# A change to a kernel

A Trainium2 kernel in Tile. Each change is traced through the code before it is run; then its result is given, and at the end why.

## The inputs

From the reference program:

~~~python
D_MODEL = 1024
BATCH = 1
SEQ = 128
DEPTH = 2
DEC_BATCH = 1
DEC_SEQ = 512
PAST_LEN = 128
GRID_W = 64
EPS = 1e-6
CHUNK = 64
SHORT_CONV = 3
N_EVEN = (DEPTH + 1) // 2
N_ODD = DEPTH // 2
HY_W = D_MODEL // 2
HY_ORDER = 2
HY_EMB = 33
HY_BANDS = (HY_EMB - 1) // 2
HY_FILTER_HIDDEN = 64
HY_TARGET = 1e-2
HY_FAST = 0.3
HY_SLOW = 1.5
M_HEADS = 4
M_DH = (D_MODEL // 2) // M_HEADS
M_W = M_HEADS * M_DH
EV_CONV = 3 * HY_W + 2 * M_W
EV_PROJ = EV_CONV + 2 * M_W + 4 * M_HEADS
EV_OUT_IN = HY_W + M_W
SSD_INNER = 2 * D_MODEL
SSD_HEADDIM = 64
SSD_HEADS = SSD_INNER // SSD_HEADDIM
SSD_GROUPS = 8
SSD_HPG = SSD_HEADS // SSD_GROUPS
SSD_STATE = 128
SSD_CONV_DIM = SSD_INNER + 2 * SSD_GROUPS * SSD_STATE
OD_PROJ = SSD_INNER + SSD_CONV_DIM + 2 * SSD_HEADS
FFN_HIDDEN = -(-8 * D_MODEL // (3 * 256)) * 256
kernel_name = "hybrid_hyena_mlstm_ssd_prefix_diffusion_step"
~~~

The reference program's inputs, by name, type and shape:

~~~text
x_prompt: float32 [1, 128, 1024]
x_sample: float32 [1, 512, 1024]
state_mlstm_C: float32 [1, 1, 2, 4, 128, 128]
state_mlstm_n: float32 [1, 1, 2, 4, 128]
state_mlstm_m: float32 [1, 1, 2, 4]
state_ssd: float32 [1, 1, 2, 32, 64, 128]
c: float32 [1, 1024]
c_ctx: float32 [1024]
mod_w: float32 [2, 1024, 6144]
mod_b: float32 [2, 6144]
norm1_g: float32 [2, 1024]
norm2_g: float32 [2, 1024]
ffn_w1: float32 [2, 1024, 2816]
ffn_w3: float32 [2, 1024, 2816]
ffn_w2: float32 [2, 2816, 1024]
final_g: float32 [1024]
ev_in_w: float32 [1, 1024, 3600]
ev_conv_w: float32 [1, 3, 2560]
ev_conv_b: float32 [1, 2560]
hy_w1: float32 [1, 33, 64]
hy_b1: float32 [1, 64]
hy_w2: float32 [1, 64, 64]
hy_b2: float32 [1, 64]
hy_w3: float32 [1, 64, 2048]
hy_freq: float32 [1, 64]
hy_bias: float32 [1, 2, 512]
m_gate_b: float32 [1, 16]
m_norm_g: float32 [1, 512]
ev_out_w: float32 [1, 1024, 1024]
od_in_w: float32 [1, 1024, 6208]
od_conv_w: float32 [1, 3, 4096]
od_conv_b: float32 [1, 4096]
ssd_dt_bias: float32 [1, 2, 32]
ssd_A_log: float32 [1, 2, 32]
ssd_D: float32 [1, 32]
ssd_norm_g: float32 [1, 2048]
od_out_w: float32 [1, 2048, 1024]
~~~

## The kernel

This version passes the check below. Parts that the changes do not touch are left out, as marked.

~~~python
from contextlib import nullcontext
import numpy as np
import concourse.bass as bass
import concourse.tile as tile
from concourse import mybir
F32 = mybir.dt.float32
F32R = mybir.dt.float32r
BF16 = mybir.dt.bfloat16
AF = mybir.ActivationFunctionType
ALU = mybir.AluOpType
T = 640
NC = 128
# ... lines 13 to 26 left out
KT = 2
# ... lines 28 to 35 left out
NR = 8
PS = dict(mm=4, aux=3, md=1)
# ... lines 38 to 68 left out
def layout(P):
    P = {k: np.asarray(v) for k, v in P.items()}
# ... lines 71 to 81 left out
    modb = np.repeat(P["mod_b"].reshape(2, 6, 8, 128).transpose(3, 0, 1, 2)[..., None], 2, -1)
    g = np.stack([P["norm1_g"][0], P["norm2_g"][0], P["norm1_g"][1], P["norm2_g"][1], P["final_g"]])
    ng = np.repeat(g.reshape(5, 8, 128).transpose(2, 0, 1)[..., None], 2, -1)
# ... lines 85 to 131 left out
def even_layout(P, A, ng, modb):
# ... lines 133 to 148 left out
    A["cst"] = np.concatenate([v.reshape(128, -1) for v in (
        np.eye(128, dtype=np.float32), ng, modb, gb, cols(P["m_norm_g"][0]), cw, hyb)], 1)
# ... lines 151 to 155 left out
    fl = [hy_feats(512, i) for i in lat]
    fc = [hy_feats(128, i) for i in ctx]
    A["hya"] = np.concatenate([P["hy_w1"][0]] + [a for a, _ in fl + fc], 1)
    tc = np.concatenate([b.reshape(-1, 128) for _, b in fl + fc], 0)
# ... lines 160 to 237 left out
class Kern:
    def __init__(self, tc, I, O):
        self.tc, self.nc, self.I, self.O = tc, tc.nc, I, O
    def build(self):
        tc = self.tc
        with tc.tile_pool(name="const", bufs=1) as cp, \
             tc.tile_pool(name="w", bufs=1) as wp, \
             tc.tile_pool(name="hbuf", bufs=1) as hp, \
             tc.tile_pool(name="tmp", bufs=1) as tp, \
             tc.tile_pool(name="dram", bufs=1, space=bass.MemoryType.DRAM) as dp:
            self.cp, self.wp, self.hp, self.tp, self.dp = cp, wp, hp, tp, dp
            self.modA, self.bg, self.rp, self.flip, self.mid = {}, [], None, True, False
# ... lines 250 to 252 left out
            with self.psum("f", mm=3, aux=3, md=0):
                self.ffn(0, lambda d: self.ev_out(1, [d], "ab"))
            with self.psum("o", mm=3, aux=3, md=2):
                last = self.odd()
            with self.psum("g", mm=3, aux=3, md=0):
# ... lines 258 to 265 left out
            self.k, self.pool = k, k.tc.tile_pool(name="ps" + name, bufs=1, space=bass.MemoryType.PSUM,
                                                  reuse_waits="tile")
# ... lines 268 to 271 left out
    def tick(self, n=1):
        for _ in range(n):
# ... lines 274 to 277 left out
                except StopIteration:
                    self.bg.pop(0)
    def settle(self):
        while self.bg and self.open:
            self.tick()
    def even(self):
        nc, tc, I = self.nc, self.tc, self.I
        right = dict(bufs=1, side="right", reuse_waits="tile")
        cvp = tc.tile_pool(name="cv", bufs=1, reuse_waits="tile")
        self.cv = cvp.__enter__()
        with tc.tile_pool(name="mat", **right) as matp:
            with tc.tile_pool(name="qkv", **right) as vp:
                with self.psum("s", **PS), tc.tile_pool(name="filt", **right) as fp:
# ... lines 291 to 297 stand in the diff
                    with tc.manual_schedule(engines={mybir.EngineType.PE}):
                        for c in START:
                            if c == "g":
                                get(0), get(8)
                            else:
                                next(gens[c])
                    h2 = self.h2
                    self.filter_loads(fp, self.mu[:, 0:1])
                    self.load_mats(matp, self.hL[LM].bitcast(F32)[:, 0:1])
                    self.filt = self.filter(fp, h2)
                    self.bg.append(self.mod(0, (2, 3, 4, 5), fp, 4, self.mu[:, 0:1]))
                    self.conv_pads(self.cv, 1)
                    self.mid = True
                    self.mlstm_in(vp, get)
                    self.mid = False
                    for _ in self.filt:
# ... lines 314 to 316 left out
                with self.psum("m", **PM), tc.tile_pool(name="ml", **right) as mp:
# ... lines 318 to 321 left out
            with self.psum("h", fw=4, iv=3, md=1), tc.tile_pool(name="hy", **right) as yp:
# ... lines 323 to 330 left out
                for i, step in enumerate(HS.split()):
                    if i == MD:
                        self.bg.append(self.mod(1, HM, yp, 2))
# ... lines 334 to 336 left out
                    elif step[0] == "x":
                        self.yH, self.yL = [], []
                        self.y_tiles(range(4, 8))
                        for h in range(4):
                            self.split(self.k4[:, h], self.yH[h], self.yL[h])
# ... lines 342 to 346 left out
                    else:
                        o, half = int(step[1]), int(step[2])
                        if step[0] == "f":
                            Y[o, half] = self.hy_forward(yp, half, o)
                        else:
                            self.hy_inverse(yp, half, o, Y[o, half])
# ... lines 353 to 355 left out
                for d in range(4):
                    for s, e, q in ((0, 128, 0), (128, 640, 1)):
                        z = self.z[d][:, s + q:e + q]
                        self.split(z, self.yH[4 + d][:, s:e], self.yL[4 + d][:, s:e])
    def y_tiles(self, ds):
        for d in ds:
            self.yH.append(self.hb("H", d))
            self.yL.append(self.hb("L", d))
    def hyena_in(self, get, which, tag):
        for b in which:
# ... lines 366 to 372 left out
    def ev_out(self, part, ds, tag="mm"):
        i = 4 * part
        for d in ds:
            j = 32 + 4 * PAIRS.index(d) if part else 4 * d
            p = self.block(self.get, j, self.yH[i:i + 4], self.yL[i:i + 4], tag)
            self.residual(d, p, self.modA[0, 2])
# ... lines 379 to 386 left out
    def load_mats(self, p, after=None):
        nc, I = self.nc, self.I
        if after is not None:
            nc.gpsimd.tensor_copy(self.t(p, (128, 4096), "fwd")[:, 0:1], after)
# ... lines 391 to 397 left out
    def load_inv(self, p, m, after=None):
        nc, I = self.nc, self.I
        if after is not None:
            nc.gpsimd.tensor_copy(m[:, :, 0, 0:1], after.unsqueeze(1).to_broadcast([128, 8, 1]))
# ... lines 402 to 409 left out
    def split(self, src, h, lo, eng=None):
        self.nc.scalar.activation(h, src, AF.Copy)
        (eng or self.nc.vector).tensor_tensor(lo, src, h.bitcast(F32), op=ALU.subtract)
    def sine(self, a, b, ps, fr, fb):
        nc = self.nc
        magic = float(1.5 * 2 ** 23)
        nc.scalar.activation(a, ps, AF.Identity, scale=fr, bias=fb)
        nc.vector.tensor_scalar(b, a, float(1 / (2 * np.pi)), magic, op0=ALU.mult, op1=ALU.add)
        nc.vector.tensor_scalar(b, b, magic, None, op0=ALU.subtract)
        c1 = 6.28125
        c2 = float(np.float32(2 * np.pi - c1))
        nc.vector.scalar_tensor_tensor(a, b, -c1, a, op0=ALU.mult, op1=ALU.add)
        nc.vector.scalar_tensor_tensor(a, b, -c2, a, op0=ALU.mult, op1=ALU.add)
        nc.vector.tensor_scalar(a, a, 3.1415925, -3.1415925, op0=ALU.min, op1=ALU.max)
        nc.scalar.activation(a, a, AF.Sin)
    def filter_loads(self, p, after):
        nc = self.nc
        c = p.tile([128, 525], F32, name="hyc")
        nc.gpsimd.tensor_copy(c[:, 0:1], after)
        nc.sync.dma_start(c, self.I["hyc"])
        self.fl = dict(delta=c[:, 0:512], negt=c[:, 512:524], sgn=c[:, 524:525])
# ... lines 431 to 437 stand in the diff
            nc.vector.tensor_tensor(w[64:128, cs], r[64:128], w[64:128, cs].bitcast(F32), op=ALU.subtract)
        self.fl["hyw3"] = w
    def sines(self, p, a, b):
        nc = self.nc
        w2, hv = b[:, 0:64], b[:, 64:67]
        fb = p.tile([64, 2], F32, name="hyfb")
# ... lines 444 to 451 stand in the diff
            self.sine(u, v, ps[0:64, :], hv[:, 0:1], fb[:, 0:1])
            yield
        for i, (u, v) in enumerate(uv):
            ps = self.ps("aux")
            nc.tensor.matmul(ps[0:64, :], w2, u, start=True, stop=True)
            self.sine(u, v, ps[0:64, :], hv[:, 0:1], fb[:, 1:2])
            for c in (768, 1408, 1472):
                if c // 512 == i:
                    nc.vector.memset(u[:, c % 512:c % 512 + 1], 0.0)
            cs = slice(512 * i, 512 * i + 512)
            for j in range(2):
                nc.scalar.activation(h2[64 * j:64 * j + 64, cs], u, AF.Copy)
            nc.vector.tensor_tensor(h2l[0:64, cs], u, h2[0:64, cs].bitcast(F32), op=ALU.subtract)
            self.h2 = h2, h2l
            yield
    def filter(self, p, h2):
        nc, f_ = self.nc, self.fl
# ... lines 469 to 493 stand in the diff
                    for ut in range(2):
# ... lines 495 to 517 stand in the diff
                nc.tensor.matmul(o_, self.fwdc[:, 0, q], H[:, q], start=True, stop=False)
                nc.tensor.matmul(o_, self.fwdc[:, 0, q], L[:, q], start=False, stop=False)
                nc.tensor.matmul(o_, self.fwdc[:, 1, q], H[:, q], start=False, stop=True)
            st = self.t(p, (128, 2, 256), "kst", KT)
# ... lines 522 to 534 stand in the diff
                nc.scalar.activation(win[:, i], f_["delta"][:, 256 * half:256 * half + 256], AF.Exp,
                                     scale=f_["negt"][:, tcol[F]:tcol[F] + 1])
                w = j * 1024 + o * 512 + 256 * half
                o_, cs, ws = ps[:, 256 * i:256 * i + 256], slice(c0[F], c0[F] + 128), slice(w, w + 256)
                nc.tensor.matmul(o_, h2[0][:, cs], f_["hyw3"][:, ws], start=True, stop=False)
                nc.tensor.matmul(o_, h2[1][:, cs], f_["hyw3"][:, ws], start=False, stop=True)
            k = self.t(p, (128, 2, 256), f"kw{j}", 1)
            nc.vector.tensor_tensor(fl(k), ps, fl(win), op=ALU.mult)
            if first and j == 0:
                nc.scalar.activation(fl(acc), fl(k), AF.Abs)
            else:
# ... lines 546 to 555 stand in the diff
        nc.vector.tensor_tensor(acc[:, 0], acc[:, 0], acc[:, 1], op=ALU.add)
        for c in range(2):
            nc.tensor.matmul(ps[:, c:c + 1], acc[0:rows, 0, 128 * c:128 * c + 128], self.ones[0:rows, 0:1],
                             start=True, stop=True)
        v = self.hnorm[:, li, o]
        nc.vector.reciprocal(v[:, 2 * half:2 * half + 2], ps[:, 0:2])
    def shifts(self, pool, p, scale=1.0, bias=0.0):
        t = self.t(pool, (128, 2), "shifts", 4)
        self.nc.vector.tensor_scalar(t, p[1][:, 256:258], scale, bias, op0=ALU.mult, op1=ALU.add)
        return t
    def conv(self, p, y, w, raw=None):
        nc = self.nc
        U = self.U[self.nconv % len(self.U)]
        self.nconv += 1
        src = ((1, 0, p[0][:, 0:128]), (130, 128, p[0][:, 128:384]), (386, 384, p[1][:, 0:256]))
        for o, t, q in src:
            n = q.shape[-1]
            if raw is None:
                nc.scalar.activation(U[:, o:o + n], q, AF.Copy)
            else:
                nc.vector.tensor_tensor(U[:, o:o + n], q, self.rb[:, t:t + n], op=ALU.mult)
        if raw is not None:
# ... lines 578 to 583 left out
    def hy_forward(self, p, half, o):
        nc = self.nc
        fl = lambda v: v.rearrange("p a b -> p (a b)")
        pa, pd, pc = self.ps("fw"), self.ps("fw"), self.ps("fw")
        for ci in range(2):
            z = self.z[2 * half + ci]
            af = self.t(p, (128, 640), "fold", 1)
            nc.vector.tensor_tensor(af[:, 0:256], z[:, 129:385], z[:, 640:384:-1], op=ALU.add)
            nc.vector.tensor_tensor(af[:, 256:512], z[:, 129:385], z[:, 640:384:-1], op=ALU.subtract)
            nc.vector.tensor_tensor(af[:, 512:576], z[:, 0:64], z[:, 127:63:-1], op=ALU.add)
            nc.vector.tensor_tensor(af[:, 576:640], z[:, 0:64], z[:, 127:63:-1], op=ALU.subtract)
            for q in range(2):
                nc.tensor.transpose(pa[:, 256 * q + 128 * ci:256 * q + 128 * ci + 128],
                                    af[:, 128 * q:128 * q + 128], self.ident)
                nc.tensor.transpose(pd[:, 256 * q + 128 * ci:256 * q + 128 * ci + 128],
                                    af[:, 256 + 128 * q:384 + 128 * q], self.ident)
            nc.tensor.transpose(pc[:, 128 * ci:128 * ci + 128], af[:, 512:640], self.ident)
        aH, aL, dH, dL = [self.t(p, (128, 2, 256), f"ad{i}", 1, F32R) for i in range(4)]
        cH, cL = [self.t(p, (128, 256), f"adc{i}", 1, F32R) for i in range(2)]
        self.split(pa, fl(aH), fl(aL))
        self.split(pd, fl(dH), fl(dL))
        self.split(pc[:, 0:256], cH, cL)
        src = {"a": (aH, aL), "d": (dH, dL)}
        Y = {}
        for par in range(2):
            C, S = self.ps("fw"), self.ps("fw")
            for ps, q, (H, L) in ((C, 2 * par, src["ad"[par]]), (S, 2 * par + 1, src["da"[par]])):
                for f in range(2):
                    o_ = ps[:, 256 * f:256 * f + 256]
                    for tt in range(2):
                        mh, ml = (self.fwd[q, s][:, tt, 128 * f:128 * f + 128] for s in range(2))
                        nc.tensor.matmul(o_, mh, H[:, tt], start=tt == 0, stop=False)
                        nc.tensor.matmul(o_, mh, L[:, tt], start=False, stop=False)
                        nc.tensor.matmul(o_, ml, H[:, tt], start=False, stop=tt == 1)
            kC, kS = [self.t(p, (128, 512), f"hk{i}", 1) for i in range(2)]
            for k, q in ((kC, 2 * par), (kS, 2 * par + 1)):
                nc.sync.dma_start(k.rearrange("p (a b) -> p a b", a=2),
                                  self.kd[o, q][:, :, 256 * half:256 * half + 256])
            if half:
# ... lines 623 to 627 left out
        C = self.ps("fw")
        for q in range(2):
            o_ = C[:, 256 * q:256 * q + 256]
            nc.tensor.matmul(o_, self.fwdc[:, 0, q], cH, start=True, stop=False)
            nc.tensor.matmul(o_, self.fwdc[:, 0, q], cL, start=False, stop=False)
            nc.tensor.matmul(o_, self.fwdc[:, 1, q], cH, start=False, stop=True)
        kC, kS = [self.t(p, (128, 256), f"hkc{i}", 1) for i in range(2)]
        for k, q in ((kC, 0), (kS, 1)):
            nc.sync.dma_start(k, self.kdc[o, q][:, 256 * half:256 * half + 256])
        slots = [self.t(p, (128, 256), f"Yc{i}", 2, F32R) for i in range(4)]
# ... lines 638 to 640 left out
    def hy_inverse(self, p, half, o, Y):
        nc = self.nc
        for ci in range(2):
            ct = 2 * half + ci
# ... lines 645 to 650 left out
            for i, (ps, (H, L), q) in enumerate(terms):
                for f in range(2):
                    h, l = (v[:, 256 * f + 128 * ci:256 * f + 128 * ci + 128] for v in (H, L))
                    mh, ml = (self.inv[q, s][:, f] for s in range(2))
                    nc.tensor.matmul(ps[:, 0:258], h, mh, start=i < 2 and f == 0, stop=False)
                    nc.tensor.matmul(ps[:, 0:258], l, mh, start=False, stop=False)
# ... lines 657 to 659 left out
                    nc.tensor.matmul(ps[:, 0:258], h, ml, start=False, stop=i >= 2 and f == 1)
            Uc = self.ps("iv")
            for q, nm in enumerate(("re", "im")):
                H, L = Y[nm, 2]
                nc.tensor.matmul(Uc[:, 0:132], H[:, cs], self.invc[:, 0, q], start=q == 0, stop=False)
                nc.tensor.matmul(Uc[:, 0:132], L[:, cs], self.invc[:, 0, q], start=False, stop=False)
                nc.tensor.matmul(Uc[:, 0:132], H[:, cs], self.invc[:, 1, q], start=False, stop=q == 1)
            us = self.t(p, (128, 390), "us", 1)
            nc.scalar.activation(us[:, 0:258], U[:, 0:258], AF.Copy, scale=pv)
            nc.scalar.activation(us[:, 258:390], Uc[:, 0:132], AF.Copy, scale=pvc)
            y = self.t(p, (128, 641), "hyy", 1)
            stt, add, sub = nc.vector.scalar_tensor_tensor, ALU.add, ALU.subtract
            nc.gpsimd.memset(y[:, 128:129], 0.0)
            stt(y[:, 129:385], V[:, 1:257], pv, us[:, 1:257], op0=ALU.mult, op1=add)
            stt(y[:, 640:384:-1], V[:, 0:256], pv, us[:, 0:256], op0=ALU.mult, op1=sub)
            nc.gpsimd.tensor_tensor(y[:, 0:64], us[:, 259:323], us[:, 325:389], op=add)
            nc.gpsimd.tensor_tensor(y[:, 127:63:-1], us[:, 258:322], us[:, 324:388], op=sub)
            stt(z[:, 0:385], z[:, 0:385], self.hyb[:, o, ct:ct + 1], y[:, 0:385], op0=ALU.mult, op1=add)
            stt(z[:, 385:641], z[:, 385:641], self.hyb[:, o, ct:ct + 1], y[:, 385:641], op0=ALU.mult, op1=sub)
            nc.gpsimd.tensor_tensor(z, z, gate, op=ALU.mult)
    def spectral(self, p, C, S, kC, kS, n, fix, out):
# ... lines 681 to 690 left out
        nc.gpsimd.tensor_tensor(t1, t1, t2, op=ALU.subtract)
        self.split(t1, out[0], out[1])
        self.split(t3, out[2], out[3])
    def mlstm_in(self, p, get):
        nc, I = self.nc, self.I
# ... lines 696 to 727 left out
    def values(self, p):
        nc, I = self.nc, self.I
        self.v4 = [p.tile([128, 4, 129], F32, name=f"v4{c}") for c in range(5)]
        for half in range(2):
            w = [self.unit_split(I["wv"][half, ku]) for ku in range(2)]
            for t in range(5):
                ps = self.ps()[:, 0:256]
                ts = slice(128 * t, 128 * t + 128)
# ... lines 736 to 761 left out
        nc, I = self.nc, self.I
# ... lines 763 to 813 left out
        self.ml = M, MN, MP, UL, ends
    def mlstm_weights(self, p):
        nc, I = self.nc, self.I
# ... lines 817 to 835 left out
        self.ml = M, MN, MP, UL, sel, wa, em
    def mlstm(self, p):
        nc, I = self.nc, self.I
# ... lines 839 to 874 left out
        C = {}
# ... lines 876 to 880 left out
        for i, (d, c) in enumerate(seq):
            we = wa[:, d, 1, c]
            kw = self.t(p, (128, 4, 128), "r", NR)
# ... lines 884 to 886 left out
            for hp in range(2):
                ps = self.ps("aux")
                for j in range(2):
                    h = 2 * hp + j
                    o_ = ps[:, 129 * j:129 * j + 129]
# ... lines 892 to 915 left out
        for c in range(5):
# ... lines 917 to 945 left out
            for hp in range(2):
                den = self.t(p, (128, 2, 2), "den", 2)
                nums = {}
                for d in range(2):
                    ps = self.ps("aux")
                    for i in range(2):
                        h = 2 * hp + i
                        o_ = ps[:, 129 * i:129 * i + 129]
# ... lines 954 to 961 left out
                for i in range(2):
                    o_ = h_[:, 2 * hp + i]
# ... lines 964 to 971 left out
    def odd(self):
        nc, tc, I = self.nc, self.tc, self.I
# ... lines 974 to 978 left out
        with tc.tile_pool(name="yz", **right) as zp:
            self.zp, self.yz = zp, []
            acc = zp.tile([128, T], F32, name="sacc")
            ng = zp.tile([128, 16], F32, name="sng")
            nc.scalar.dma_start(ng, I["sng"])
            with tc.tile_pool(name="gate", **right) as self.gp:
                with tc.tile_pool(name="ssd", **right) as sp:
# ... lines 986 to 992 left out
    def od_out(self, acc, ng, gates):
        nc, tc, I = self.nc, self.tc, self.I
        right = dict(bufs=1, side="right", reuse_waits="tile")
        g1 = self.modA[1, 2]
        with tc.tile_pool(name="yk", **right) as kp, tc.tile_pool(name="nrmo", **right) as self.nq:
            yH, yL = [], []
            for k in range(12):
# ... lines 1000 to 1002 left out
                H, L = [self.t(kp, (128, T), f"h{x}{k}", 1, F32R) if k < 8 else self.hb(x, k - 4) for x in "HL"]
# ... lines 1004 to 1008 left out
            rs = self.rstd_from([acc], 1.0 / 2048)
# ... lines 1010 to 1012 left out
            for k in range(12, 16):
                H, L = [self.hb(x, k - 12) for x in "HL"]
# ... lines 1015 to 1037 left out
    def load_x(self, src, after=None):
# ... lines 1039 to 1042 left out
    def ssd(self, p, acc):
        nc, I = self.nc, self.I
        stt = nc.vector.scalar_tensor_tensor
        get = self.stream(I["odw"], NPL)
        fl = lambda v: v.rearrange("p a b -> p (a b)")
# ... lines 1048 to 1052 left out
        for n, shape in (("dtv", (128, 2)), ("sD", (128, 16)), ("onq", (128, 2)), ("onv", (128, 1)),
                         ("dmask", (128, 4)), ("gm", (128, 4))):
# ... lines 1055 to 1063 left out
        QT, VT = self.ssd_dt(p, k, pd)
        i0 = 8
        for g in range(8):
            if g % 4 == 0:
                LT, RV, R = self.ssd_rows(p, k, QT, VT, g // 4)
# ... lines 1069 to 1143 left out
        ps = self.ps("aux")
# ... lines 1145 to 1152 left out
        ps = self.ps("aux")
# ... lines 1154 to 1164 left out
    def ssd_rows(self, p, k, QT, VT, s):
        nc = self.nc
        LT = []
        RV = self.t(p, (128, T), "RV", 1, F32R)
        selq = self.t(p, (128, 2, 2, 128), "S0", 1, F32R)
        nc.gpsimd.dma_start(selq, self.I["selq"])
        for d in range(3):
            src, sel, on, out = (VT, k["selv"][:, s], k["onv"], RV)
            if d < 2:
                out = self.t(p, (128, T), f"LT{d}", 1, F32R)
                src, sel, on = QT, selq[:, s, d], k["onq"][:, d:d + 1]
# ... lines 1176 to 1189 left out
    def ssd_group(self, p, k, g, cv, LT, RV, R, idb, mkb):
        nc, I = self.nc, self.I
        stt = nc.vector.scalar_tensor_tensor
        fl = lambda v: v.rearrange("p a b -> p (a b)")
# ... lines 1194 to 1211 left out
        ts = lambda c: slice(off(c), off(c) + 128)
# ... lines 1213 to 1224 left out
        E, W, EA = {}, {}, {}
# ... lines 1226 to 1234 left out
        def state(d, c):
# ... lines 1236 to 1239 left out
            nc.tensor.matmul(ps, xB[c][:, 256:384], fl(xw), start=True, stop=True)
            if c == 0:
                new = self.t(p, (128, 4, 64), "xw", 2)
                nc.scalar.activation(fl(new), ps, AF.Copy)
                nc.sync.dma_start(self.O["sS"][g, d], fl(new))
# ... lines 1245 to 1251 left out
        def intra(c):
            ps = self.ps("aux")
            nc.tensor.matmul(ps[:, 0:128], BT[:, ts(c)], CT[:, ts(c)], start=True, stop=True)
# ... lines 1255 to 1262 left out
            nc.vector.tensor_tensor(yo, ps[:, 128:384].rearrange("p (b l) -> p b l", b=2), xT[:, :, ts(c)],
                                    op=ALU.add)
        def inter_decays(c):
            EA[c] = EA[c + 1] = self.t(p, (128, 2, 2, 256), "EA", 1)
            for d in range(2):
# ... lines 1268 to 1271 left out
                nc.scalar.activation(fl(EA[c][:, d]), ps, AF.Exp)
        def inter(c):
# ... lines 1274 to 1276 left out
            for d in range(2):
                for b in range(2):
                    nc.tensor.matmul(pi[:, 256 * d + 128 * b:256 * d + 128 * b + 128],
                                     S[d, c][:, 128 * b:128 * b + 128], CT[:, ts(c)], start=True, stop=True)
# ... lines 1281 to 1296 left out
    def ps(self, tag="mm"):
        if tag == "ab":
            self.flip = not self.flip
            tag = ("mm", "aux")[self.flip]
        return self.pp.tile([128, 512], F32, name=tag, tag=tag, bufs=self.psb[tag])
    def hb(self, x, k, n=T):
        return self.t(self.hp, (128, 644), f"h{x}{k}", 1, F32R)[:, 0:n]
    def t(self, pool, shape, tag, bufs=1, dt=F32):
        return pool.tile(list(shape), dt, name=tag, tag=tag, bufs=bufs)
    def consts(self, p):
        nc, cp, I = self.nc, self.cp, self.I
        cond = self.t(self.tp, (128, 256), "modev")
        nc.sync.dma_start(cond.rearrange("p (k c) -> p k c", k=8), I["cond"])
        self.ones = cp.tile([128, 128], F32, name="ones")
# ... lines 1311 to 1314 left out
        b = cp.tile([64, 67], F32, name="hyb")
# ... lines 1316 to 1319 left out
        cst = cp.tile([128, 493], F32, name="cst")
        nc.sync.dma_start(cst, I["cst"])
        self.ident = cst[:, 0:128]
        self.ng, self.modb, self.gateb, self.mng, self.evcw, self.hyb = (
# ... lines 1324 to 1330 left out
    def raw_unit(self, src, n=1024):
        r = self.t(self.wp, (128, 1024), "wraw", 4)[:, 0:n]
        self.nc.sync.dma_start(r, src)
        return r
    def mod_0(self, slots):
        nc = self.nc
        ms = {v: self.cp.tile([128, 8, 2], F32, name=f"mod0_{v}") for v in (0, 1)}
        self.modA[0, 0], self.modA[0, 1] = ms[0], ms[1]
        rs = []
        def load(n, gate=None):
            for _ in range(n):
                i = len(rs)
                p, tag, bufs = slots[i]
                r = self.t(p, (128, 1024), tag, bufs)
                if gate is not None and i < 15:
                    nc.gpsimd.tensor_copy(r[:, 0:1], gate)
                nc.sync.dma_start(r, self.I["mod0"][i // 8, 1 - i // 4 % 2, i % 4])
                rs.append(r)
        load(8)
        def turn(half, v, ps, ev):
            hs = slice(4 * half, 4 * half + 4)
            pt = self.ps()
            nc.tensor.transpose(pt[:, 0:128], ev, self.ident)
            nc.vector.tensor_tensor(ms[v][:, hs], pt[:, 0:128].rearrange("p (j c) -> p j c", j=4)[:, :, 0:2],
                                    self.modb[:, 0, v, hs], op=ALU.add)
            if v:
                nc.vector.scalar_tensor_tensor(ms[v][:, hs], ms[v][:, hs], 1.0, self.ng[:, 0, hs],
                                               op0=ALU.add, op1=ALU.mult)
        yield
        for half in range(2):
            if half:
                load(8, rs[G0][:, 0:1])
            last = None
            for v in (1, 0):
                ps = self.ps()
                for k in range(8):
                    r = rs[8 * half + 4 * (1 - v) + k // 2]
                    for j in range(4):
                        o = 512 * (k % 2) + 128 * j
                        nc.tensor.matmul(ps[32 * j:32 * j + 32, 0:128], self.scond[:, 32 * k:32 * k + 32],
                                         r[:, o:o + 128], start=k == 0, stop=k == 7)
                    if k % 2:
                        yield
                    if k == 1 and last:
                        turn(half, *last)
                        yield
                ev = self.t(self.tp, (128, 256), "modev", 1)[:, 0:128]
                nc.scalar.activation(ev, ps[:, 0:128], AF.Copy)
                last = v, ps, ev
            turn(half, *last)
            self.mu = r
# ... lines 1382 to 1399 stand in the diff
            ps = ps if k0 else self.ps("md")
            for k in reversed(range(k0, k1)):
                r = rs.pop()
                for j in range(4):
                    with self.tc.high_priority() if k < k1 - 1 or j else nullcontext():
                        nc.tensor.matmul(ps[32 * j:32 * j + 32, 0:256], self.scond[:, 32 * k:32 * k + 32],
                                         r[:, 256 * j:256 * j + 256], start=k == G - 1, stop=k == 8 - G)
            for j in range(i + 1, min(i + 1 + G, n)):
# ... lines 1408 to 1429 stand in the diff
        for i, d in enumerate(order):
            t = self.t(self.nq, (128, T), *sq[i > 0]) if i or sq[0] else self.t(self.rp, (128, T), "rb")
            nc.scalar.activation(t, self.x[d], AF.Square)
            if 0 < i < n:
                (add or nc.vector.tensor_tensor)(accs[0], accs[0], t, op=ALU.add)
            else:
                accs.append(t)
            yield
        self.rb = self.rstd_from(accs, 1.0 / 1024, bits, wide)
        yield
    def rstd_from(self, accs, scale, bits=False, wide=False):
        *_, rb = self.rstd_steps(accs, scale, bits, wide)
        return rb
    def rstd_steps(self, accs, scale, bits, wide=False):
        nc = self.nc
        tag = "md" if self.psb["md"] > 1 else "mm"
        pc = self.ps(tag)
        for b in range(5):
            for i, a in enumerate(accs):
# ... lines 1449 to 1460 left out
        parts_ = ((0, 320, 2), (320, T, 4)) if wide else ((0, T, 0),)
# ... lines 1462 to 1464 left out
        yield
        for s, e in GRP:
            b0, b1 = s // 128, e // 128
            out = self.ps(tag)
            nc.vector.tensor_tensor(dg[:, s:e].rearrange("p (b t) -> p b t", t=128),
                                    self.ident.unsqueeze(1).to_broadcast([128, b1 - b0, 128]),
# ... lines 1471 to 1474 left out
            for a, b, o in parts_:
                a, b = max(a, s), min(b, e)
                if a < b:
                    nc.scalar.activation(rb[:, a + o:b + o], out[:, a - s:b - s], AF.Copy)
        yield rb
# ... lines 1480 to 1488 left out
    def rsqrt_bits(self, out, ms, scale, t):
# ... lines 1490 to 1493 left out
        for _ in range(3):
# ... lines 1495 to 1497 left out
    def norm_0(self, more):
        nc = self.nc
        k4 = self.t(self.cv, (128, 4, T), "k4")
        sq = [k4[:, i] for i in range(4)] + [self.t(self.cv, (128, 641), "stage", 2)[:, 0:T] for _ in range(2)]
# ... lines 1502 to 1504 left out
        for i, (a, b) in enumerate(((0, 1), (2, 3), (4, 5), (0, 2), (6, 7), (4, 6), (0, 4))):
# ... lines 1506 to 1508 left out
        yield
# ... lines 1510 to 1512 left out
        yield
        A, sh = self.modA[0, 1], self.modA[0, 0]
        self.hH, self.hL = [], []
        for d in range(8):
            hH, hL = self.hb("H", d), self.hb("L", d)
            tt = self.t(self.cv, (128, 641), "stage", 2)[:, 0:T]
            for s, e, c in CLS:
                a, b = A[:, d, c:c + 1], sh[:, d, c:c + 1]
                if d in TP:
                    nc.scalar.activation(tt[:, s:e], self.x[d][:, s:e], AF.Identity, scale=a, bias=b)
                else:
                    nc.vector.tensor_scalar(tt[:, s:e], self.x[d][:, s:e], a, b, op0=ALU.mult, op1=ALU.add)
            nc.scalar.activation(hH, tt, AF.Copy)
            (nc.gpsimd if d in LP else nc.vector).tensor_tensor(hL, tt, hH.bitcast(F32), op=ALU.subtract)
            self.hH.append(hH)
            self.hL.append(hL)
            if d % 4 == 3:
                yield
    def unit_split(self, src, eng=None):
        r = self.raw_unit(src.rearrange("p k c -> p (k c)"))
        h, lo = [self.t(self.wp, (128, 1024), f"w{x}", 2, F32R) for x in ("hi", "lo")]
        self.split(r, h, lo, eng)
        return h, lo
    def stream(self, src, pool=0):
        nc = self.nc
        have = {}
        def get(i):
            u = i // 8
            if u not in have:
                if len(have) > 1:
                    del have[min(have)]
                have[u] = self.unit_split(src[u], nc.gpsimd if u < pool else None)
# ... lines 1545 to 1550 left out
    def blocks(self, get, which, rh, rl, ks=None):
        nc = self.nc
        n, T_ = len(rh), rh[0].shape[-1]
        P = [(self.ps(tag)[:, 0:384], self.ps(tag)[:, 0:T_ - 384]) for _, tag in which]
        for k0, k1 in ks or ((0, n),):
            for (i0, _), (pA, pB) in zip(which, P):
# ... lines 1557 to 1569 left out
    def ffn(self, l, last):
        nc = self.nc
        g2 = self.modA[l, 5]
        right = dict(bufs=1, side="right", reuse_waits="tile")
        with self.tc.tile_pool(name=f"hT{l}", **right) as hq, self.tc.tile_pool(name=f"fw{l}", **right) as wq:
            with self.tc.tile_pool(name=f"ffn{l}", **right) as fp:
# ... lines 1576 to 1587 left out
    def raw_h(self, p, A, sh):
# ... lines 1589 to 1592 left out
        for d in range(8):
            H, L = [self.hb(x, (d + 4) % 8, 642) for x in "HL"]
# ... lines 1595 to 1606 left out
    def norm_quads(self, hq, fp, A, sh, last):
        nc = self.nc
        X = {}
        N = 322
        vec, sub = nc.vector.tensor_tensor, ALU.subtract
        def parts_of(n, p, nms, tag):
            H, L = (self.t(p, (128, n), f"h{x}{tag}", 1, F32R) for x in "HL")
# ... lines 1614 to 1630 left out
        for k in range(4):
            b = []
            for d in (k, k + 4):
                tt = self.t(fp, (128, 2 * N), f"nt{k % 2}", 2)
# ... lines 1635 to 1652 left out
            late = k, b1, b2, P1
# ... lines 1654 to 1659 left out
    def run_units(self, l, p, wq, X, g):
        I = self.I
# ... lines 1662 to 1674 left out
        with self.tc.manual_schedule():
            for i, u in enumerate(units):
                prev = units[i - 1] if i else None
                nxt = units[i + 1] if i + 1 < len(units) else None
                late = nxt and not (u.hidden and nxt.hidden)
# ... lines 1680 to 1700 left out
    def last_parts(self, u):
        H, L = [self.hb(x, u.j - 18) for x in "HL"]
# ... lines 1703 to 1706 left out
    def hidden_parts(self, p, wq, units, i, U, T4, last):
# ... lines 1708 to 1710 left out
        N = 320
# ... lines 1712 to 1714 left out
        pool, sub, add = self.nc.gpsimd.tensor_tensor, ALU.subtract, ALU.add
# ... lines 1716 to 1718 left out
        tiles = {v.j: v for v in units if v.hidden}
# ... lines 1720 to 1839 left out
class Unit:
# ... lines 1841 to 1843 left out
        pool, tag, bufs = where
        h, lo = (self.k.t(pool, (128, 1024), "wg" if tag == "g" else "w" + x + tag, bufs, F32R) for x in ("hi", "lo"))
        return h[:, 0:2 * self.n], lo[:, 0:2 * self.n]
    def prep(self, step):
        k, n = self.k, self.n
        nc = k.nc
        vec, sub, copy = nc.vector.tensor_tensor, ALU.subtract, lambda o, v: nc.scalar.activation(o, v, AF.Copy)
# ... lines 1851 to 1890 left out
        self.k, self.p, self.src, self.X, self.e, self.g, self.W = k, p, src, U, e, g, {}
# ... lines 1892 to 1919 left out
class HiddenTile(Unit):
    hidden, n, N, K = True, 512, 322, 4
    def __init__(self, k, p, wq, src, X, j, first):
        self.k, self.p, self.src, self.X, self.j, self.first, self.W = k, p, src, X, j, first, {}
        g, f = (p, "g", WG), (wq, f"f{(j + 2) % 3}", 1)
        self.where = ((k.wp, "", 2),) + (((wq, "f2", 1), g) if j % 6 == 1 and j > 1 else (g, f))
    def tiles(self):
        N = self.N
# ... lines 1928 to 1930 left out
    def products_first(self):
        nc = self.k.nc
        vec, pool, add, mul = nc.vector.tensor_tensor, nc.gpsimd.tensor_tensor, ALU.add, ALU.mult
# ... lines 1934 to 1936 left out
        A, C, D = self.A, self.C, self.D
        E, F = [self.k.ps("ab")[:, 0:self.N] for _ in range(2)]
# ... lines 1939 to 1951 left out
        vec(self.u3, self.u3, F, op=add)
# ... lines 1953 to 1959 left out
        vec, pool, add, mul = nc.vector.tensor_tensor, nc.gpsimd.tensor_tensor, ALU.add, ALU.mult
# ... lines 1961 to 1985 left out
        stt, add, mul = nc.vector.scalar_tensor_tensor, ALU.add, ALU.mult
# ... lines 1987 to 1996 left out
def kernel(**inputs):
# ... lines 1998 to 2001 left out
    I = {k: nc.dram_tensor("in_" + k, v.shape, mybir.dt.from_np(v.dtype), kind="ExternalInput").ap()
# ... lines 2003 to 2008 left out
def unpack(R):
    y = R["y"].transpose(1, 0, 2).reshape(1024, T).T
    C = R["mC"].transpose(0, 2, 1, 3)[None, None]
# ... lines 2012 to 2014 left out
~~~

## The check

Each version is built for the chip and then run in the instruction-level simulator with its race detector on. The run must end, and the outputs must be finite and agree with the reference within bounds. A version can fail by a data race, a semaphore race, a deadlock, NaN or inf, wrong values, a read of memory that it has not written, or a refusal by the build. The simulator fills memory that was never written with NaN and refuses most reads of bytes that still belong to an earlier tile. Tile gives a tile its slot at its first write; tiles of one tag take their slots in the order in which the code first writes them, while other ready work may be reordered; a deadlock over slots is found when the kernel is built. The race detector takes semaphore waits and drains, with what follows from them, as order. Queue order serves between TensorE's matmuls and transposes, except in the row-tile case below; on another engine it does not order a compute instruction's write after an earlier compute instruction's read, whatever the distance. It also counts as data races, when nothing orders them, two engines on one PSUM bank and 32-partition quadrant, reads included; two matmuls from different row tiles of one tiling mode into one bank and quadrant; and two Pool instructions in which different Q7 cores both read or both write the same 16 partitions, the cores being counted from each operand's start partition. A wait on an engine's compute instruction covers its earlier compute instructions. Most reads of SBUF or PSUM bytes last written under another tensor's name are refused, padding included.

## Change 1, to the kernel above

~~~diff
--- before.py
+++ after.py
@@ -291,7 +291,7 @@
                     a, b, sq = self.consts(vp)
                     self.nq = vp
                     m = self.mod_0([(self.wp, t, 4 if t == "wraw" else 2) for t in WT] +
-                                   [(fp, "kb", 6)] * 6 + [(fp, "modr", 4)] * 3)
+                                   [(fp, "kf", 1)] + [(fp, "kb", 4)] * 4 + [(fp, "modr", 4)] * 4)
                     gens = dict(m=m, s=self.sines(fp, a, b), r=self.norm_0(sq))
                     next(m)
                     get = self.stream(I["evw"])
@@ -431,7 +431,7 @@
         w = p.tile([128, 2048], F32R, name="hyw3")
         for i in range(4):
             cs = slice(512 * i, 512 * i + 512)
-            r = self.t(p, (128, 512), ("kw0", "kw1", "ksum", "win")[i])
+            r = self.t(p, (128, 512), ("kw0", "kw1", "win", "win")[i], 1 + (i > 1))
             nc.gpsimd.tensor_copy(r[:, 0:1], after)
             nc.sync.dma_start(r, self.I["hyw3"][:, cs])
             nc.scalar.activation(w[:, cs], r, AF.Copy)
@@ -444,8 +444,8 @@
         nc.vector.tensor_scalar(fb, hv[:, 1:3], hv[:, 0:1], None, op0=ALU.mult)
         h2, h2l = (p.tile([128, 1536], F32R, name=n) for n in ("h2", "h2l"))
         nc.gpsimd.memset(h2l[64:128].bitcast(F32), 0.0)
-        uv = [[self.t(p, (64, 512), t, KT if t == "kst" else 1) for t in ts]
-              for ts in (("win", "kw0"), ("ksum", "kw1"), ("kst", "kst"))]
+        uv = [[self.t(p, (64, 512), t, 1 if t[:2] == "kw" else 2) for t in ts]
+              for ts in (("win", "kw0"), ("win", "kw1"), ("kst", "kst"))]
         for i, (u, v) in enumerate(uv):
             ps = self.ps("aux")
             nc.tensor.matmul(ps[0:64, :], a[:, 0:64], a[:, 64 + 512 * i:576 + 512 * i], start=True, stop=True)
@@ -469,25 +469,19 @@
         self.hnorm = self.cp.tile([128, 2, 2, 4], F32, name="hnorm")
         self.kd = self.dp.tile([2, 4, 128, 2, 512], F32, name="kd")
         self.kdc = self.dp.tile([2, 2, 128, 512], F32, name="kdc")
-        tt, pool, add, sub = nc.vector.tensor_tensor, nc.gpsimd.tensor_tensor, ALU.add, ALU.subtract
         fl = lambda v: v.rearrange("p a b -> p (a b)")
+        at = (0, 3, 2, 1)
         for o, half in [(o, h) for o in range(2) for h in range(2)]:
             acc = self.t(p, (128, 2, 256), "kacc", 1)
             parts_ = []
             for ut in range(2):
-                s, d = self.windowed(p, h2, o, half, [F * 256 + ut * 128 for F in range(4)],
-                                     [F * 2 + ut for F in range(4)], acc, ut == 0)
-                f = self.t(p, (128, 4, 256), "kb", 6)
-                pool(f[:, 0], s[:, 0], s[:, 1], op=add)
-                pool(f[:, 1], d[:, 0], d[:, 1], op=sub)
-                pool(f[:, 2], s[:, 0], s[:, 1], op=sub)
-                pool(f[:, 3], d[:, 0], d[:, 1], op=add)
-                H = self.t(p, (128, 4, 256), "kb", 6, F32R)
-                L = self.t(p, (128, 4, 256), "kb", 6, F32R)
-                self.split(fl(f), fl(H), fl(L))
-                parts_.append((H, L))
+                sd = self.windowed(p, h2, o, half, [F * 256 + ut * 128 for F in range(4)],
+                                   [F * 2 + ut for F in range(4)], acc, ut == 0)
+                f = self.t(p, (128, 4, 256), "kf", 1)
+                for i, op in enumerate((ALU.add, ALU.subtract)):
+                    nc.vector.tensor_tensor(f[:, 2 * i:2 * i + 2], sd[:, :, 0], sd[:, :, 1], op=op)
+                parts_.append(self.split_kb(p, f))
                 yield
-            self.hy_norm(acc, 0, o, half, 128)
             for q in range(4):
                 ps = self.ps("aux")
                 for f in range(2):
@@ -495,23 +489,21 @@
                         H, L = parts_[ut]
                         mh, ml = (self.fwd[q, s][:, ut, 128 * f:128 * f + 128] for s in range(2))
                         o_ = ps[:, 256 * f:256 * f + 256]
-                        nc.tensor.matmul(o_, mh, H[:, q], start=ut == 0, stop=False)
-                        nc.tensor.matmul(o_, mh, L[:, q], start=False, stop=False)
-                        nc.tensor.matmul(o_, ml, H[:, q], start=False, stop=ut == 1)
+                        nc.tensor.matmul(o_, mh, H[:, at[q]], start=ut == 0, stop=False)
+                        nc.tensor.matmul(o_, mh, L[:, at[q]], start=False, stop=False)
+                        nc.tensor.matmul(o_, ml, H[:, at[q]], start=False, stop=ut == 1)
                 st = self.t(p, (128, 2, 256), "kst", KT)
                 nc.scalar.activation(fl(st), ps, AF.Copy)
                 nc.scalar.dma_start(self.kd[o, q][:, :, 256 * half:256 * half + 256], st)
+            self.hy_norm(acc, 0, o, half, 128)
             yield
             acc = self.t(p, (128, 2, 256), "kacc", 1)
-            s, d = self.windowed(p, h2, o, half, [1024 + F * 128 for F in range(4)], [8 + F for F in range(4)],
-                                 acc, True)
-            self.hy_norm(acc, 1, o, half, 64)
-            f = self.t(p, (128, 2, 256), "kb", 6)
-            for q, v in enumerate((s, d)):
-                nc.vector.scalar_tensor_tensor(f[:, q], v[:, 1], f_["sgn"], v[:, 0], op0=ALU.mult, op1=ALU.add)
-            H = self.t(p, (128, 2, 256), "kb", 6, F32R)
-            L = self.t(p, (128, 2, 256), "kb", 6, F32R)
-            self.split(fl(f), fl(H), fl(L))
+            sd = self.windowed(p, h2, o, half, [1024 + F * 128 for F in range(4)], [8 + F for F in range(4)],
+                               acc, True)
+            f = self.t(p, (128, 2, 256), "kf", 1)
+            nc.vector.scalar_tensor_tensor(f, sd[:, :, 1], f_["sgn"], sd[:, :, 0],
+                                           op0=ALU.mult, op1=ALU.add)
+            H, L = self.split_kb(p, f)
             ps = self.ps("aux")
             for q in range(2):
                 o_ = ps[:, 256 * q:256 * q + 256]
@@ -522,13 +514,19 @@
             nc.scalar.activation(fl(st), ps, AF.Copy)
             for q in range(2):
                 nc.scalar.dma_start(self.kdc[o, q][:, 256 * half:256 * half + 256], st[:, q])
+            self.hy_norm(acc, 1, o, half, 64)
             yield
+    def split_kb(self, p, f):
+        H, L = (self.t(p, f.shape, "kb", 4, F32R) for _ in range(2))
+        self.nc.scalar.activation(H, f, AF.Copy)
+        self.nc.vector.tensor_tensor(L, f, H.bitcast(F32), op=ALU.subtract)
+        return H, L
     def windowed(self, p, h2, o, half, c0, tcol, acc, first):
         nc, f_ = self.nc, self.fl
         fl = lambda v: v.rearrange("p a b -> p (a b)")
         kw = []
         for j in range(2):
-            win = self.t(p, (128, 2, 256), "win", 1)
+            win = self.t(p, (128, 2, 256), "win", 2)
             ps = self.ps("aux")
             for i in range(2):
                 F = 2 * j + i
@@ -546,10 +544,10 @@
                 nc.scalar.activation(fl(win), fl(k), AF.Abs)
                 (nc.vector if AV[j] else nc.gpsimd).tensor_tensor(fl(acc), fl(acc), fl(win), op=ALU.add)
             kw.append(k)
-        s = self.t(p, (128, 2, 256), "ksum", 1)
-        nc.vector.tensor_tensor(fl(s), fl(kw[0]), fl(kw[1]), op=ALU.add)
-        nc.vector.tensor_tensor(fl(kw[1]), fl(kw[0]), fl(kw[1]), op=ALU.subtract)
-        return s, kw[1]
+        sd = self.t(p, (128, 2, 2, 256), "ksd", 1)
+        for i, op in enumerate((ALU.add, ALU.subtract)):
+            nc.vector.tensor_tensor(sd[:, i], kw[0], kw[1], op=op)
+        return sd
     def hy_norm(self, acc, li, o, half, rows):
         nc = self.nc
         ps = self.ps("aux")
@@ -1382,18 +1380,35 @@
             yield
     def mod(self, l, which, pool, G, after=None):
         nc = self.nc
-        n, rs = 8 * len(which), []
+        n, rs, late = 8 * len(which), [], None
+        def turn(v, ev):
+            pt = self.ps("md")
+            for h in range(2):
+                nc.tensor.transpose(pt[:, 128 * h:128 * h + 128], ev[:, 128 * h:128 * h + 128], self.ident)
+            m = self.cp.tile([128, 8, 2], F32, name=f"mod{l}_{v}")
+            src = pt[:, 0:256].rearrange("p (h j c) -> p j h c", h=2, j=4)
+            mv = m.rearrange("p (j h) c -> p j h c", h=2)
+            nc.vector.tensor_tensor(mv, src[:, :, :, 0:2], self.modb[:, l, v].rearrange("p (j h) c -> p j h c", h=2),
+                                    op=ALU.add)
+            if v in (1, 4):
+                nc.vector.scalar_tensor_tensor(m, m, 1.0, self.ng[:, 2 * l + (v == 4)],
+                                               op0=ALU.add, op1=ALU.mult)
+            self.modA[l, v] = m
+            self.open = False
         def load(i):
             r = self.t(pool, (128, 1024), "modr", G)
-            if after is not None and i < G - 1:
+            if after is not None and i < G:
                 nc.gpsimd.tensor_copy(r[:, 0:1], after)
             nc.sync.dma_start(r, self.I["modw"][6 * l + which[i // 8] - 2, i % 8])
             rs.append(r)
         for i in range(G):
             load(i)
         for i in range(n):
-            self.open = i % 8 >= G
+            self.open = i % 8 >= G or late is not None
             yield
+            if late:
+                turn(*late)
+                late = None
             if i % G < G - 1:
                 continue
             k0, k1 = i % 8 - G + 1, i % 8 + 1
@@ -1408,22 +1423,12 @@
                 load(j)
             if i % 8 < 7:
                 continue
-            v = which[i // 8]
             ev = self.t(self.tp, (128, 256), "modev", 1)
             nc.scalar.activation(ev, ps[:, 0:256], AF.Copy)
-            pt = self.ps("md")
-            for h in range(2):
-                nc.tensor.transpose(pt[:, 128 * h:128 * h + 128], ev[:, 128 * h:128 * h + 128], self.ident)
-            m = self.cp.tile([128, 8, 2], F32, name=f"mod{l}_{v}")
-            src = pt[:, 0:256].rearrange("p (h j c) -> p j h c", h=2, j=4)
-            mv = m.rearrange("p (j h) c -> p j h c", h=2)
-            nc.vector.tensor_tensor(mv, src[:, :, :, 0:2], self.modb[:, l, v].rearrange("p (j h) c -> p j h c", h=2),
-                                    op=ALU.add)
-            if v in (1, 4):
-                nc.vector.scalar_tensor_tensor(m, m, 1.0, self.ng[:, 2 * l + (v == 4)],
-                                               op0=ALU.add, op1=ALU.mult)
-            self.modA[l, v] = m
-            self.open = False
+            late = which[i // 8], ev
+        self.open = True
+        yield
+        turn(*late)
     def rstd_bc(self, order=range(8), add=None, n=7, sq=(("acc", 1), ("sq", 4)), bits=False, wide=False):
         nc = self.nc
         accs = []
~~~

### Trace

1. Hunks in order.
- `even`: the tail of the `mod_0` slot list goes from `kb`×6, `modr`×3 to `kf`×1, `kb`×4, `modr`×4, all in `fp`.
- `filter_loads`: the staging tiles for `hyw3` use `kw0`, `kw1`, `win`, `win`, with `win` at two slots.
- `sines`: the `uv` tags become `win`/`kw0`, `win`/`kw1`, `kst`/`kst`.
- `filter`: combined `f` under tag `kf`, a row map `at`, a helper `split_kb`, and `hy_norm` moved after the stores, in both the latent and context parts.
- `windowed`: `win` at 2 slots; one `ksd` tile [128,2,2,256] replaces `ksum` and the in-place write of `kw1`.
- `mod`: the transposes go into `turn`, run one step late; the gate on the first loads goes from `i < G - 1` to `i < G`; one extra yield at the end.

2. Slot list of `mod_0`. Does its length change? Before, 6 + 3 = 9 entries follow `WT`; after, 1 + 4 + 4 = 9. `load(8)` twice indexes `slots[0..15]`, so a `WT` of 7 entries fits (its line is left out). Then `rs[7]` is `kf`, `rs[8..11]` are `kb`, and `rs[12..15]` are `modr`. Before, `modr` held `rs[13..15]`, three of the four slots. Each tile is [128,1024] F32, 4096 bytes per partition; `kf` is also filled by (128,4,256), the same 4096 bytes.

3. Space in `fp`. Before: `win` 2 KiB, `ksum` 2 KiB, `kb` 24 KiB, in all 28 KiB. After: `win` 4, `ksd` 4, `kf` 4, `kb` 16, in all 28 KiB. The other tags keep their sizes, as `modr` already had G = 4 slots in `mod`. No growth.

4. Staging and `uv`. Slots come at first write. `uv[0]` takes a `win` and `kw0`, `uv[1]` the second `win` and `kw1`, `uv[2]` the two `kst` (`KT = 2`). In `filter_loads`, each `r` is first written by `nc.gpsimd.tensor_copy(r[:, 0:1], after)` with `after` = `self.mu[:, 0:1]`. That reads `mu`, whose tag is none of `kw0`, `kw1`, `win`. Trip 0 takes `kw0`, trip 3 the second `win`; the earlier `uv` holders are finally read by the `sines` instructions, which do not depend on these loads. No cycle arises here.

5. Does the row map keep the arithmetic? `sd[:,0]` = s and `sd[:,1]` = d. The add writes `f[:,0:2]` = (s0+s1, d0+d1); the subtract writes `f[:,2:4]` = (s0−s1, d0−d1). The old rows were s0+s1, d0−d1, s0−s1, d0+d1 for q = 0..3. `at = (0, 3, 2, 1)` selects f0, f3, f2, f1, matching all four. The context part computes `sd[:, :, 1]*sgn + sd[:, :, 0]`, both rows as before. All these operands are SBUF and on VectorE.

6. `kb` with 4 slots. Two `ut` trips take H, L, H, L, all four. The context `split_kb` needs two of them back; the last readers are the q loop's matmuls, coded before it. The single `kf` slot is read by the ACT copy and the VectorE subtract of `split_kb` before the next `f`. Nothing here waits on something later.

7. `hy_norm` moved. `acc` (`kacc`, one slot) is last used in `hy_norm`, coded before the next `self.t(p, ..., "kacc", 1)`. Its `aux` tile is requested after the q-loop tiles, each evacuated by an ACT copy to `st`. The order of values is unaffected.

8. The delayed `turn`. At i = 7, `ev` is made and `late` is set. At i = 8, `self.open` is true; after the yield `turn` takes `md`, whose former tile was last read by the `ev` copy, and sets `open` False. The next accumulation tile `md` comes at i = 11 (G = 4, `k0` = 0), after it. `modev` has one slot; the next `ev` is at i = 15, after the transposes of the first. The last group (i = 31) leaves `late`, then `open = True`, a yield, and `turn`; `settle` ticks while `open`. The delay is sound on the printed lines.

9. The gate of `mod`. Which tile is `after`? In `mod_0`, `self.mu = r` follows the last loop over `k`; at half = 1, v = 0, k = 7, `r = rs[8 + 4 + 3]` = `rs[15]`, the last `modr` tile. `even` calls `self.mod(0, (2, 3, 4, 5), fp, 4, self.mu[:, 0:1])`, so the same pool and tag `modr`, with 4 slots, is used.

10. Old run: `modr` holds `rs[13..15]` with one slot free. Load 0 takes the free one, loads 1 and 2 those of `rs[13]`, `rs[14]`, load 3 that of `rs[15]` = `mu`. The gate ran for i = 0, 1, 2 only; load 3 began with its DMA, which reads no `mu`.

11. New run: `modr` is filled by `rs[12..15]`. Load 0 takes the slot of `rs[12]`, load 1 of `rs[13]`, load 2 of `rs[14]`. Load 3 needs the fourth slot, `mu`'s. With `i < G` its first write is now `nc.gpsimd.tensor_copy(r[:, 0:1], after)`, which reads `mu`. The slot is released only after all accessors of `mu`, and this copy is one of them. It waits for a slot that its own completion must free.

12. Could load 3 take another slot instead? Loads 0 to 2 are consumed only at i = 3, where `for k in reversed(range(k0, k1))` pops `rs` from the end: load 3's tile goes into the k = 3 matmul with `start=k == G - 1`, and loads 2, 1, 0 follow into the same accumulation. Their slots free only after matmuls accumulating behind load 3. So no slot comes free. A different `WT` length changes nothing as long as `rs[15]` is a `modr` tile: four simultaneously live tiles need every slot, `mu`'s included, and each of them is gated by a read of `mu`.

13. For the later `mod(1, HM, yp, 2)`, `after` is None, so no gate runs there.

14. Weighing. Steps 3 to 8 close. Step 11 is a cycle on every schedule, since it comes from the tile's release rule rather than from timing, and it is met at the build's slot allocation. The forecast is that the build finds a deadlock over the `modr` slots at the fourth gated load.

Verdict before the run: it deadlocks (chance of passing: 4 in 100).

### Result

The version deadlocked.

~~~text
DeadlockException: Deadlock detected!
Tile modr_620 (needed by I-621, InstTensorCopy from kernel.py::1401) is waiting for a slot of tag 'modr' (without tag= or offset=, a tile's tag is its name) of pool 'filt' (bufs=4); all of that tag's slots are held by modr_407, modr_611, modr_614, modr_617.
Tile whi_3574 (needed by I-3576, InstActivation from kernel.py::411) is waiting for a slot of tag 'whi' (without tag= or offset=, a tile's tag is its name) of pool 'w' (bufs=2); all of that tag's slots are held by whi_3444, whi_3509.
Tile wraw_3832 (needed by I-3833, InstDMACopy from kernel.py::1331) is waiting for a slot of tag 'wraw' (without tag= or offset=, a tile's tag is its name) of pool 'w' (bufs=4); all of that tag's slots are held by wraw_3572, wraw_3637, wraw_3702, wraw_3767.
If the tiles on a line above must be live at the same time, raise bufs= for their tag or give some of them another tag.
  line 2010, in kernel: with tile.TileContext(nc, schedule_with_timeline_sim=True) as tc:
~~~

## Trying a fix

Step 11 already found this fault. `modr_620`, first written by I-621, the `InstTensorCopy` of `load(3)`, waits while `modr_407`, likely `mu`, and `modr_611`, `modr_614`, `modr_617`, loads 0 to 2, hold all four `modr` slots. The fourth load must start without reading `mu`.

~~~diff
--- before.py
+++ after.py
@@ -1398,5 +1398,5 @@
         def load(i):
             r = self.t(pool, (128, 1024), "modr", G)
-            if after is not None and i < G:
+            if after is not None and i < G - 1:
                 nc.gpsimd.tensor_copy(r[:, 0:1], after)
             nc.sync.dma_start(r, self.I["modw"][6 * l + which[i // 8] - 2, i % 8])
~~~

Load 3 begins with its DMA again, so every reader of `mu` is coded before it and the slot can be released. Slot counts and the `filt` total stay as the change has them. The `whi` and `wraw` waits are likely consequences of the stalled weights. The remaining risk is a fault hidden by the build stop, in the delayed `turn` with its extra yield or in the new slots of `kf`, `kb` and `win`; the trace found none there. Chance of passing: 86 in 100.

The patched version passed the check.

The pass confirms that the fourth load's read of `mu` was the fault, and that no second one shows in this check; no run tested the delayed `turn` or the new slots alone. The patched version was not run on a chip. The patch cures the fault and gives up one line of the change, the gate on load 3. The message does not name `modr_407` as `mu`; that is read from the code, and the pass bears it out, since the patch takes away only load 3's read of `mu`. The reading of the `whi` and `wraw` waits given with the patch is likely, not shown.

## Why change 1 failed

The rule that decides is Tile's: a slot is released only after all accessors of the tile that holds it, so an instruction that reads the holder cannot be the first write of the tile that takes its place. The cycle follows from that rule and the printed lines. Before the change the bound `i < G - 1` kept this cycle out: the load that takes `mu`'s slot began with a DMA that reads no `mu`.

On a chip. The build stops while the instructions are being ordered, so no program exists and nothing reaches a chip.

The trace in hindsight. The forecast was right, by the right cause. Steps 11 and 12 decided it, and both hold: the first finds the read, the second rules out the other three slots. Recounted, `rs[8 + 4 + 3]` is `rs[15]`, the space sums are 28 KiB on both sides, and `at` selects f0, f3, f2, f1 as step 5 says.

Step 2 inferred the length of `WT`, a left-out line; the result fits it. The patched version, which differs from the failing one only in the gate's bound, shows that steps 3 to 8 hid no other failure of this check.

To carry over. When a change gates the first write of a pool tile on a read of another tile, check whether that other tile holds the slot the new one needs. If every slot of the tag is taken and the gate reads the only holder that could leave, the gate waits on itself.
